# A change to a kernel

A Trainium2 kernel in Tile. Each change is traced through the code before it is run; then its result is given, and at the end why.

## The inputs

From the reference program:

~~~python
D_MODEL = 1024
BATCH = 1
SEQ = 1024
DEPTH = 1
GRID_W = 64
CTX_LEN = 256
EPS = 1e-6
CONV_W = 4
N_BRANCH = 3
S5_WIDTH = D_MODEL // 2
S5_GROUP = 16
S5_GROUPS = S5_WIDTH // S5_GROUP
S5_STATE = 64
M2_HEAD_DIM = 64
M2_INNER = D_MODEL
M2_HEADS = M2_INNER // M2_HEAD_DIM
M2_GROUPS = 4
M2_HPG = M2_HEADS // M2_GROUPS
M2_STATE = 64
M2_CHUNK = 128
M2_CONV_DIM = M2_INNER + 2 * M2_GROUPS * M2_STATE
LRU_WIDTH = D_MODEL // 2
LRU_BLOCKS = 8
LRU_BLOCK = LRU_WIDTH // LRU_BLOCKS
LRU_C = 8.0
N_EXPERTS = 16
CAPACITY = 2
D_EXPERT = D_MODEL
D_IN = S5_WIDTH + M2_INNER + M2_CONV_DIM + 2 * M2_HEADS + 2 * LRU_WIDTH + N_BRANCH * D_MODEL
kernel_name = 'hybrid_s5_ssd_rglru_ecmoe_diffusion'
~~~

## The kernel

This version passes the check below. Parts that the changes do not touch are left out, as marked.

~~~python
import math
from contextlib import ExitStack
import concourse.bass as bass
import concourse.tile as tile
from concourse import mybir
from concourse._compat import with_exitstack
F32 = mybir.dt.float32
F32R = mybir.dt.float32r
U32 = mybir.dt.uint32
I32 = mybir.dt.int32
AF = mybir.ActivationFunctionType
ALU = mybir.AluOpType
AX = mybir.AxisListType
PSUM = bass.MemoryType.PSUM
DRAM = bass.MemoryType.DRAM
P = 128
D = 1024
KC = 8
S = 1024
SC = 256
ST = S + SC
EPS = 1e-6
WPRI = 1500
T5B = 7
ERAW = 26
S5B = {"Pm": 1, "Gt": 2, "co": 1, "si": 1, "rho": 1, "M": 2}
TWO_PI = 2.0 * math.pi
INV_2PI = 1.0 / TWO_PI
MAGIC = 1.5 * 2.0 ** 23
RC1 = 6.28125
RC2 = TWO_PI - RC1
OFF_U, OFF_Z, OFF_XBC, OFF_DT, OFF_XL, OFF_GL, OFF_G = 0, 512, 1536, 3072, 3104, 3616, 4128
def dap(t, off, dims):
    return bass.AP(tensor=t.tensor, offset=t.offset + off, ap=[list(d) for d in dims])
@with_exitstack
def backbone(ctx: ExitStack, tc: tile.TileContext, I, out, dbg=None, stop=None):
    nc = tc.nc
    V, A, G, T, Y = nc.vector, nc.scalar, nc.gpsimd, nc.tensor, nc.sync
    def emit(name, t, dt=F32):
        if dbg is None:
            return
        shape = tuple(t.shape)
        o = nc.dram_tensor("dbg_" + name, shape, dt, kind="ExternalOutput").ap()
        Y.dma_start(o, t)
        dbg.append("dbg_" + name)
    cp = ctx.enter_context(tc.tile_pool(name="const", bufs=1))
    dr = ctx.enter_context(tc.tile_pool(name="dram", bufs=1, space=DRAM))
    wstack = ctx.enter_context(ExitStack())
    wp = wstack.enter_context(tc.tile_pool(name="wp", bufs=2))
    psstack = ctx.enter_context(ExitStack())
    psp = psstack.enter_context(tc.tile_pool(name="psp", bufs=1, space=PSUM, reuse_waits="tile"))
    bankh = [lambda nm: psp.tile([P, 512], F32, tag="b", name=nm, bufs=5)]
    def bank(name):
        return bankh[0](name)
    def pbank(name):
        return psp.tile([P, 512], F32, tag="pp", name=name, bufs=3)
    ident = cp.tile([P, P], F32, name="ident")
    jp = cp.tile([P, P], F32, name="jp")
    G.iota(jp, pattern=[[1, P]], base=0, channel_multiplier=-1, allow_small_or_imprecise_dtypes=True)
    V.tensor_scalar(ident, jp, 0.0, None, op0=ALU.is_equal)
    mle = cp.tile([P, P], F32, name="mle")
    V.tensor_scalar(mle, jp, 0.0, None, op0=ALU.is_ge)
    mge = cp.tile([P, P], F32, name="mge")
    V.tensor_scalar(mge, jp, 0.0, None, op0=ALU.is_le)
    ones = cp.tile([P, P], F32, name="ones")
    V.memset(ones, 1.0)
    epsc = cp.tile([P, 1], F32, name="epsc")
    V.memset(epsc, EPS)
    hstack = ExitStack()
    hp = hstack.enter_context(tc.tile_pool(name="hp", bufs=1))
    hxh = hp.tile([P, KC, S], F32R, name="hxh")
    hxl = hp.tile([P, KC, S], F32R, name="hxl")
    cstack = ExitStack()
    hcp = cstack.enter_context(tc.tile_pool(name="hcp", bufs=1, reuse_waits="tile"))
    hch = hcp.tile([P, KC, SC], F32R, name="hch")
    hcl = hcp.tile([P, KC, SC], F32R, name="hcl")
    pcols = cp.tile([P, P], F32, name="pcols")
    ccols = cp.tile([P, 64], F32, name="ccols")
    with tc.tile_pool(name="pq", bufs=1, reuse_waits="tile") as pq:
        prow = pq.tile([P, P], F32, name="prow")
        PC = {}
        at = 0
        G.memset(prow, 0.0)
        for nm, src, n in (("b_mod", I["b_mod"], 48), ("n1g", I["norm1_g"], 8), ("m2g", I["m2_norm_g"], 8),
                           ("m2cb", I["m2_conv_b"], 12), ("lcb", I["lru_conv_b"], 4),                            ("lba", I["lru_b_a"], 8), ("lbx", I["lru_b_x"], 8), ("llam", I["lru_lam"], 8)):
# ... lines 86 to 88 left out
        crow = pq.tile([64, P], F32, name="crow")
# ... lines 90 to 95 left out
        V.tensor_copy(ccols, pb[:, P:P + 64])
    def pc(nm, k):
        return pcols[:, PC[nm] + k:PC[nm] + k + 1]
    with tc.tile_pool(name="p0", bufs=1, reuse_waits="tile") as p0:
        craw = p0.tile([P, KC, 2], F32, name="craw")
        Y.dma_start(craw[:, :, 0], dap(I["c"], 0, [[KC, P], [1, KC]]))
        Y.dma_start(craw[:, :, 1], dap(I["c_ctx"], 0, [[KC, P], [1, KC]]))
        scc = cp.tile([P, KC, 2], F32, name="scc")
        A.activation(scc, craw, AF.Silu)
        ss = p0.tile([P, 10], F32, name="ss")
        xhT = [p0.tile([P, ST], F32, name=f"xhT{k}") for k in range(KC)]
        xts = []
        for i in range(10):
            xt = p0.tile([P, D], F32, tag="xt", name=f"xt{i}", bufs=5)
# ... lines 110 to 112 left out
            jk = p0.tile([P, D], mybir.dt.bfloat16, tag="jk", name=f"jk{i}", bufs=1)
            A.activation(jk, xt, AF.Square, accum_out=ss[:, i:i + 1])
            v = p0.tile([P, 4], F32, tag="v", name=f"v{i}", bufs=3)
# ... lines 116 to 134 left out
        pm = bank("pm")
        for j in range(KC):
            wm = p0.tile([P, 2048], F32, tag="wm", name=f"wm{j}", bufs=2)
# ... lines 138 to 140 left out
        mrow = p0.tile([2, 2048], F32, tag="wm", name="mrow", bufs=2)
# ... lines 142 to 148 left out
        modT = p0.tile([P, 16, 2], F32, name="modT")
        V.tensor_add(modT, pmt[:, 0:32].rearrange("p (k e) -> p k e", e=2),
                     pcols[:, PC["b_mod"]:PC["b_mod"] + 16][:, :, None].to_broadcast([P, 16, 2]))
        gs = p0.tile([P, 8, 2], F32, name="gs")
# ... lines 153 to 164 left out
    def load_w(src, ld, col, m, nk, nm):
        with tc.high_priority(offset=WPRI):
            raw = wp.tile([P, nk, m], F32, tag="raw", name="raw_" + nm, bufs=3)
            Y.dma_start(raw, dap(src, col, [[ld, P], [P * ld, nk], [1, m]]))
            hi = wp.tile([P, nk, m], F32R, tag="whi", name="whi_" + nm, bufs=2)
            lo = wp.tile([P, nk, m], F32R, tag="wlo", name="wlo_" + nm, bufs=2)
            A.copy(hi, raw)
            V.tensor_sub(lo, raw, hi.bitcast(F32))
        return hi, lo
    def mm3(ps, wh, wl, xh, xl, nk, first=True, last=True):
        for k in range(nk):
            T.matmul(ps, wh(k), xh(k), start=(first and k == 0), stop=False)
            T.matmul(ps, wh(k), xl(k), start=False, stop=False)
            T.matmul(ps, wl(k), xh(k), start=False, stop=(last and k == nk - 1))
    def proj(col, m, joint, nm, evac):
        hi, lo = load_w(I["w_in"], 7200, col, m, KC, nm)
        chunks = [(0, 512, hxh, hxl, 0), (512, 512, hxh, hxl, 512)]
        if joint:
            chunks.append((1024, 256, hch, hcl, 0))
        for (t0, n, xh, xl, s0) in chunks:
            ps = pbank(f"pj_{nm}_{t0}")
            mm3(ps[:m, :n], lambda k: hi[:, k, :], lambda k: lo[:, k, :], lambda k: xh[:, k, s0:s0 + n], lambda k: xl[:, k, s0:s0 + n], KC)
            with tc.high_priority(offset=WPRI):
                evac(ps, t0, n)
    s5_dram = dr.tile([4, P, S], F32, name="s5_dram")
    xcd = [dr.tile([P, 1283], F32, name=f"xcd{t}") for t in range(4)]
    gld = [dr.tile([P, S], F32, name=f"gld{t}") for t in range(4)]
    xbcd = [dr.tile([P, 2, S], F32, name=f"xbcd{t}") for t in range(4)]
    bcd = [dr.tile([P, 2, S], F32, name=f"bcd{t}") for t in range(4)]
    dt = cp.tile([P, 320], F32, name="dt")
    xed = dr.tile([10, P, 4, 512], F32, name="xed")
    btd = dr.tile([10, P, 256], F32, name="btd")
    szd = [dr.tile([P, 2, S], F32, name=f"szd{t}") for t in range(4)]
    dtb = cp.tile([32, 1], F32, name="dtb")
    Y.dma_start(dtb, dap(I["m2_dt_bias"], 0, [[1, 32], [1, 1]]))
    with tc.tile_pool(name="p1", bufs=1, reuse_waits="tile") as p1:
        NT = 19
        lam = p1.tile([P, 2, 32], F32, name="lam")
        pl = bank("pl")
        for e, nm in enumerate(("s5_lam_re", "s5_lam_im")):
            ln = p1.tile([32, 2, 64], F32, tag="ln", name=f"ln{e}", bufs=2)
# ... lines 206 to 208 left out
        step = p1.tile([P, 32], F32, name="step")
# ... lines 210 to 212 left out
        arai = p1.tile([P, 2, 32], F32, name="arai")
        V.tensor_mul(arai, lam, step[:, None, :].to_broadcast([P, 2, 32]))
        a8 = p1.tile([P, 2, 32], F32, name="a8")
        V.tensor_scalar(a8, arai, 8.0, None, op0=ALU.mult)
        nA = p1.tile([P, NT], F32, name="nA")
# ... lines 218 to 225 left out
        nJ = p1.tile([P, 160], F32, name="nJ")
# ... lines 227 to 230 left out
        pidx = p1.tile([64, 4], F32, name="pidx")
        G.iota(pidx[:, 0:1], pattern=[[1, 1]], base=0, channel_multiplier=1, allow_small_or_imprecise_dtypes=True)
        par = p1.tile([64, 2], F32, name="par")
# ... lines 234 to 238 left out
        eye16 = p1.tile([64, 16], F32, name="eye16")
        V.reduce_sum(eye16, ident[0:64, 0:64].rearrange("p (g o) -> p o g", o=16), axis=AX.X)
        d16 = p1.tile([64, 8], F32, name="d16")
        Y.dma_start(d16, dap(I["s5_d"], 0, [[1, 64], [64, 8]]))
        def sincos(ang, tmp, co, si):
            V.tensor_scalar(tmp, ang, INV_2PI, MAGIC, op0=ALU.mult, op1=ALU.add)
            V.tensor_scalar(tmp, tmp, MAGIC, None, op0=ALU.subtract)
            V.scalar_tensor_tensor(ang, tmp, -RC1, ang, op0=ALU.mult, op1=ALU.add)
            V.scalar_tensor_tensor(ang, tmp, -RC2, ang, op0=ALU.mult, op1=ALU.add)
            V.tensor_scalar(ang, ang, -math.pi, math.pi, op0=ALU.max, op1=ALU.min)
            A.activation(si, ang, AF.Sin)
            A.activation(tmp, ang, AF.Sin, scale=0.5)
            A.activation(tmp, tmp, AF.Square)
            V.tensor_scalar(co, tmp, -2.0, 1.0, op0=ALU.mult, op1=ALU.add)
        pw = p1.tile([P, 2, 32, NT], F32, name="pw")
        if True:
            shp = [P, 32, NT]
            q5 = lambda nm, n: p1.tile([P, 640], F32, tag="tt", name=nm, bufs=4)[:, 0:n]
            q4 = lambda nm, n: p1.tile([P, 512], F32, tag="td", name=nm, bufs=5)[:, 0:n]
# ... lines 258 to 283 left out
            cB = p1.tile([P, 3, 32, 16], F32, name="cB")
# ... lines 285 to 298 left out
            Cn = p1.tile([P, 2, 512], F32, name="Cn")
            for e, nm in enumerate(("s5_c_re", "s5_c_im")):
                cb_ = bank(f"cb{e}")
                for b in range(4):
                    ct_ = p1.tile([P, 2, 64], F32, tag="ln", name=f"cld{e}{b}", bufs=2)
# ... lines 304 to 307 left out
        ud = [dr.tile([P, 640], F32, name=f"ud{c}") for c in range(8)]
        yd = [dr.tile([P, 4, P], F32, name=f"yd{c}") for c in range(8)]
        def u_proj(ctile):
            u = p1.tile([P, 8, 160], F32, tag="ac", name=f"ush{ctile}", bufs=3)
            def ev(ps, t0, n):
                if t0 < S:
                    h = t0 // 512
                    A.copy(u[:, :, 32 + h:160:2], ps.rearrange("p (t w) -> p t w", w=64))
                else:
                    A.copy(u[:, :, 0:32], ps[:, :n].rearrange("p (c t) -> p t c", t=8))
            proj(OFF_U + ctile * P, P, True, f"u{ctile}", ev)
            for g in range(8):
                Y.dma_start(dap(ud[2 * ctile + g // 4], (g % 4) * 160 + 7 * 16 * 640, [[640, 16], [-16 * 640, 8], [1, 160]]), u[16 * g:16 * g + 16])
        rd = [dr.tile([64, 240], F32, name=f"rd{h}") for h in range(8)]
        st5 = {}
        def s5_tab(hb):
# ... lines 324 to 326 left out
            t5 = lambda nm, n=640: p1.tile([P, n], F32, tag="tt", name=f"{nm}{hb}", bufs=4)
# ... lines 328 to 330 left out
            co = p1.tile(sh3, F32, tag="co", name=f"co{hb}", bufs=S5B["co"])
            si = p1.tile(sh3, F32, tag="si", name=f"si{hb}", bufs=S5B["si"])
            V.tensor_mul(ang, a8[:, 1, gsl, None].to_broadcast(sh3), nJ[:, None, :].to_broadcast(sh3))
            sincos(ang, tmp, co, si)
            mc = p1.tile([P, 4, 32], F32, tag="mc", name=f"mc{hb}", bufs=1)
# ... lines 336 to 339 left out
            rho = p1.tile([P, 4, P], F32, tag="rho", name=f"rho{hb}", bufs=S5B["rho"])
            r8 = p1.tile([P, 4], F32, tag="r8", name=f"r8{hb}", bufs=2)
# ... lines 342 to 351 left out
            PT = [t5("pta"), t5("ptb")]
# ... lines 353 to 359 left out
            Pm = p1.tile([P, 2, 4, P], F32, tag="Pm", name=f"Pm{hb}", bufs=S5B["Pm"])
# ... lines 361 to 370 left out
            Gt = p1.tile([P, 2, 4, 144], F32, tag="Gt", name=f"Gt{hb}", bufs=S5B["Gt"])
# ... lines 372 to 389 left out
            rsb = p1.tile([64, 240], F32, tag="rsb", name=f"rsb{hb}", bufs=2)
# ... lines 391 to 399 left out
            M = p1.tile([P, 4, P], F32, tag="M", name=f"M{hb}", bufs=S5B["M"])
# ... lines 401 to 403 left out
        def s5_dat(hb):
            ctile, half = divmod(hb, 2)
            t5 = lambda nm, n=512: p1.tile([P, n], F32, tag="td", name=f"{nm}{hb}", bufs=5)
            co, si, rho, Pm, Gt, M = st5.pop(hb)
            U = p1.tile([P, 641], F32, tag="U", name=f"U{hb}", bufs=2)
# ... lines 409 to 414 left out
            fin = p1.tile([P, 2, 4], F32, tag="fin", name=f"fin{hb}", bufs=2)
            ta = p1.tile([P, 2, 4, 32], F32, tag="ta", name=f"ta{hb}", bufs=1)
# ... lines 417 to 434 left out
            W = [t5("wa"), t5("wb")]
# ... lines 436 to 461 left out
            ys = p1.tile([P, 4, P], F32, tag="td", name=f"ys{hb}", bufs=5)
            A.copy(ys, yp)
            Y.dma_start(yd[hb], ys)
            if half == 1:
                yl = p1.tile([P, 8, P], F32, tag="ac", name=f"yl{ctile}", bufs=3)
                for g in range(8):
                    Y.dma_start(yl[16 * g:16 * g + 16], dap(yd[2 * ctile + g // 4], (g % 4) * P, [[512, 16], [16 * 512, 8], [1, P]]))
                yn = p1.tile([P, S], F32, tag="ac", name=f"yn{ctile}", bufs=3)
                A.activation(yn.rearrange("p (h t w) -> p t w h", h=2, t=8), yl.rearrange("p t (w h) -> p t w h", h=2), AF.Gelu_apprx_tanh)
                Y.dma_start(s5_dram[ctile], yn)
        def conv_proj(col, wcol, bias, nm, func, dst, tok=None):
            xp = p1.tile([P, 1286], F32, tag="xp", name="xp_" + nm, bufs=2)
            G.memset(xp[:, 0:2], 0.0)
            G.memset(xp[:, 1026:1029], 0.0)
            G.memset(xp[:, 1285:1286], 0.0)
            def ev(ps, t0, n):
                o = 2 + t0 if t0 < S else 1029
                A.copy(xp[:, o:o + n], ps[:, :n])
            proj(col, P, True, nm, ev)
            ac = p1.tile([P, 1283], F32, tag="ac", name="ac_" + nm, bufs=3)
# ... lines 482 to 492 left out
            for (c0, n) in ((8, 2), (0, 4), (4, 4)):
# ... lines 494 to 497 left out
                ts_ = p1.tile([P, 512], F32, tag="td", name=f"ts_{nm}{c0}", bufs=5)
# ... lines 499 to 504 left out
        def xl_task(t):
            conv_proj(OFF_XL + t * P, lambda k: ccols[:, 48 + 4 * k + t:49 + 4 * k + t], pc("lcb", t), f"xl{t}", None, lambda ac: Y.dma_start(xcd[t], ac))
        def gl_task(t):
            def ev(ps, t0, n):
                gt = p1.tile([P, 512], F32, tag="td", name=f"gt{t}_{t0}", bufs=5)
                A.activation(gt, ps, AF.Gelu_apprx_tanh)
                Y.dma_start(gld[t][:, t0:t0 + n], gt)
            proj(OFF_GL + t * P, P, False, f"gl{t}", ev)
        def xb_store(t, ac):
            if t < 8:
                Y.dma_start(xbcd[t // 2][:, t % 2, :], ac[:, 0:S])
                return
            for gg in range(2):
                for cpy in range(2):
                    Y.dma_start(bcd[2 * (t % 2) + gg][64 * cpy:64 * cpy + 64, (t - 8) // 2, :], ac[64 * gg:64 * gg + 64, 0:S])
        def xb_task(t):
            conv_proj(OFF_XBC + t * P, lambda k: ccols[:, 12 * k + t:12 * k + t + 1], pc("m2cb", t), f"xb{t}", AF.Silu, lambda ac: xb_store(t, ac), t)
        def dt_task():
            dtT = p1.tile([32, ST], F32, tag="ac", name="dtT", bufs=3)
            def dt_ev(ps, t0, n):
                A.activation(dtT[:, t0:t0 + n], ps[:32, :n], AF.Identity, bias=dtb)
            proj(OFF_DT, 32, True, "dt", dt_ev)
            pd = bank("pd")
            for c in range(10):
                T.transpose(pd[:, c * 32:c * 32 + 32], dtT[:, c * P:(c + 1) * P], ident[:32, :32])
            V.tensor_copy(dt, pd[:, 0:320])
        tasks = [lambda t=t: xb_task(t) for t in (8, 10, 0, 1, 2, 3, 9, 11, 4, 5, 6, 7)]
        tasks += [lambda t=t: xl_task(t) for t in range(4)] + [lambda t=t: gl_task(t) for t in range(4)]
        s5_tab(0)
        for ctile in range(4):
            u_proj(ctile)
        dt_task()
        for hb in range(8):
            if hb < 7:
                s5_tab(hb + 1)
            s5_dat(hb)
            n = 3 if hb < 4 else 2
            for _ in range(n):
                if tasks:
                    tasks.pop(0)()
        for t in tasks:
            t()
    if dbg is not None:
        emit("s5", s5_dram)
    cstack.close()
    def softplus(x, n, pool, nm):
        t = [pool.tile([P, n], F32, tag=f"sp{q}", name=f"sp{q}_{nm}", bufs=1) for q in range(3)]
        A.activation(t[0], x, AF.Abs)
        A.activation(t[0], t[0], AF.Exp, scale=-1.0)
        V.tensor_scalar(t[1], t[0], 2.0, None, op0=ALU.add)
        V.reciprocal(t[1], t[1])
        V.tensor_mul(t[0], t[0], t[1])
        V.tensor_mul(t[1], t[0], t[0])
        V.tensor_scalar(t[2], t[1], 1.0 / 15.0, None, op0=ALU.mult)
        for q in (13, 11, 9, 7, 5, 3):
            V.scalar_tensor_tensor(t[2], t[2], 1.0 / q, t[1], op0=ALU.add, op1=ALU.mult)
        V.scalar_tensor_tensor(t[2], t[2], 1.0, t[0], op0=ALU.add, op1=ALU.mult)
        V.tensor_scalar(t[1], x, 0.0, None, op0=ALU.max)
        V.scalar_tensor_tensor(x, t[2], 2.0, t[1], op0=ALU.mult, op1=ALU.add)
    lru_dram = dr.tile([4, P, S], F32, name="lru_dram")
    modd = dr.tile([4, D], F32, name="modd")
    m2_dram = [dr.tile([P, 2, S], F32, name=f"m2_dram{g}") for g in range(4)]
    rowsd = dr.tile([4, 2, 4, S], F32, name="rowsd")
    rbd = dr.tile([1, S], F32, name="rbd")
    with tc.tile_pool(name="p2", bufs=1, reuse_waits="tile") as p2:
        n3 = [P, 10, 2, 16]
        softplus(dt, 320, p2, "d")
        dtv = dt.rearrange("p (c d h) -> p c d h", c=10, d=2)
        arow = p2.tile([P, 32], F32, name="arow")
        Y.dma_start(arow, dap(I["m2_a_log"], 0, [[0, P], [1, 32]]))
        A.activation(arow, arow, AF.Exp)
        la = p2.tile(n3, F32, name="la")
        V.scalar_tensor_tensor(la.rearrange("p c d h -> p c (d h)"), dt.rearrange("p (c e) -> p c e", c=10), -1.0,
                               arow[:, None, :].to_broadcast([P, 10, 32]), op0=ALU.mult, op1=ALU.mult)
        lf = la.rearrange("p c d h -> p (c d h)")
        pA = bank("pA")
        T.matmul(pA[:, 0:320], mle, lf, start=True, stop=True)
        pT = bank("pT")
        T.matmul(pT[:, 0:320], ones, lf, start=True, stop=True)
        pB = bank("pB")
        T.matmul(pB[:, 0:320], mge, lf, start=True, stop=True)
        XA = p2.tile(n3, F32, name="XA")
        for d, pp_ in ((0, pA), (1, pB)):
            V.tensor_copy(XA[:, :, d], pp_[:, 0:320].rearrange("p (c d h) -> p c d h", c=10, d=2)[:, :, d])
        At = p2.tile(n3, F32, name="At")
        V.tensor_copy(At.rearrange("p c d h -> p (c d h)"), pT[:, 0:320])
        dtd = p2.tile(n3, F32, name="dtd")
        V.tensor_sub(dtd, At, XA)
        V.tensor_scalar(dtd, dtd, 0.0, None, op0=ALU.min)
        A.activation(dtd, dtd, AF.Exp)
        V.tensor_mul(dtd, dtd, dtv)
        decS = p2.tile([P, 10, 16], F32, name="decS")
        A.activation(decS[0:64, 0:2], At[0:64, 8:10, 0], AF.Exp)
# ... lines 598 to 600 left out
        rw = p2.tile([32, S], F32, tag="Sn", name="rw", bufs=2)
        for h in range(2):
            pr_ = bank(f"prw{h}")
            for q in range(4):
                T.transpose(pr_[0:32, q * P:(q + 1) * P], XA[:, 4 * h + q].rearrange("p d h -> p (d h)"), ident)
            V.tensor_copy(rw[:, h * 512:(h + 1) * 512], pr_[0:32, :])
        for d in range(2):
            Y.dma_start(dap(rowsd, d * 4 * S, [[8 * S, 4], [S, 4], [1, S]]), rw[16 * d:16 * d + 16])
        Dc = p2.tile([P, 8], F32, name="Dc")
        for hh in range(2):
            Y.dma_start(Dc[64 * hh:64 * hh + 64, :], dap(I["m2_d"], hh, [[0, 64], [2, 8]]))
        ssum = p2.tile([P, S], F32, name="ssum")
        cf = lambda k: (8, 9)[k] if k < 2 else k - 2
        cb = lambda k: (9, 8)[k] if k < 2 else 9 - k
        def states():
            Sp = None
            v16 = lambda t: t.rearrange("p (h e) -> p h e", h=16)
            for k in range(9):
                st = [bank(f"st{k}_{q}") for q in range(2)]
                for d, c in ((0, cf(k)), (1, cb(k))):
                    xk = p2.tile([P, 1280], F32, tag="xk", name=f"xk{k}{d}", bufs=3)
                    Y.dma_start(xk[:, 0:D].rearrange("p (g e) -> p g e", g=4), xed[c][:, :, 0:256])
                    Y.dma_start(xk[:, D:D + 256], btd[c])
                    xd = p2.tile([P, D], F32, tag="xd", name=f"xd{k}{d}", bufs=2)
                    G.tensor_mul(v16(xd), v16(xk[:, 0:D]), dtd[:, c, d, :, None].to_broadcast([P, 16, 64]))
                    for g in range(4):
                        T.matmul(st[g // 2][64 * d:64 * d + 64, (g % 2) * 256:(g % 2 + 1) * 256],
                                 xk[:, D + 64 * g:D + 64 * g + 64], xd[:, 256 * g:256 * g + 256], start=True, stop=True)
                Sn = p2.tile([P, D], F32, tag="Sn", name=f"Sn{k}", bufs=2)
                if k > 0:
                    V.tensor_mul(v16(Sn), v16(Sp), decS[:, k, :, None].to_broadcast([P, 16, 64]))
                for q in range(2):
                    sl = slice(q * 512, (q + 1) * 512)
                    if k == 0:
                        V.tensor_copy(Sn[:, sl], st[q])
                    else:
                        V.tensor_add(Sn[:, sl], Sn[:, sl], st[q])
                if k > 0:
                    Y.dma_start(xed[cf(k + 1)][0:64, :, 256:512], Sn[0:64].rearrange("p (g e) -> p g e", g=4))
                    Y.dma_start(xed[cb(k + 1)][64:128, :, 256:512], Sn[64:128].rearrange("p (g e) -> p g e", g=4))
                Sp = Sn
        def z_task(t):
            def ev(ps, t0, n):
                zt = p2.tile([P, 512], F32, tag="zt", name=f"zt{t}{t0}", bufs=2)
                A.activation(zt, ps, AF.Silu)
                Y.dma_start(szd[t // 2][:, t % 2, t0:t0 + n], zt)
            proj(OFF_Z + t * P, P, False, f"z{t}", ev)
        yps = {}
        def chunk(g, c):
            q0 = c * P
            xe = p2.tile([P, 512], F32, tag="xe", name=f"xe{g}{c}", bufs=3)
            Y.dma_start(xe, xed[c][:, g, :])
            bc_ = p2.tile([P, 2, P], F32, tag="bc", name=f"bc{g}{c}", bufs=3)
            Y.dma_start(bc_, bcd[g][:, :, q0:q0 + P])
            Bc, Cd = bc_[0:64, 0, :], bc_[:, 1, :]
            rowb = p2.tile([P, 2, 4, P], F32, tag="rowb", name=f"rowb{g}{c}", bufs=3)
            Y.dma_start(rowb.rearrange("p d h q -> p (d h) q"), dap(rowsd, g * 8 * S + q0, [[0, P], [S, 8], [1, P]]))
            dec = p2.tile([P, 4, P], F32, tag="dec", name=f"dec{g}{c}", bufs=2)
            for d in range(2):
                A.activation(dec[64 * d:64 * d + 64], rowb[64 * d:64 * d + 64, d], AF.Exp)
            pcb = bank(f"pcb{g}{c}")
            T.matmul(pcb[:, 0:P], Bc, Cd[0:64, :], start=True, stop=True)
            CB = p2.tile([P, 2, P], F32, tag="CB", name=f"CB{g}{c}", bufs=2)
            V.tensor_mul(CB[:, 0], pcb[:, 0:P], mle)
            V.tensor_mul(CB[:, 1], pcb[:, 0:P], mge)
            for d in range(2):
                for h in range(4):
                    V.tensor_scalar(rowb[:, d, h], rowb[:, d, h], XA[:, c, d, 4 * g + h:4 * g + h + 1], 0.0, op0=ALU.subtract, op1=ALU.min)
            A.activation(rowb, rowb, AF.Exp)
            for d in range(2):
                for h in range(4):
                    V.scalar_tensor_tensor(rowb[:, d, h], rowb[:, d, h], dtv[:, c, d, 4 * g + h:4 * g + h + 1], CB[:, d], op0=ALU.mult, op1=ALU.mult)
            G.tensor_mul(dec, dec, Cd[:, None, :].to_broadcast([P, 4, P]))
            if c % 4 == 0:
                for t in range(2):
                    yps[t] = bank(f"yps{g}{c}{t}")
            for t in range(2):
                for hh in range(2):
                    h = 2 * t + hh
                    o_ = yps[t][64 * hh:64 * hh + 64, (c % 4) * P:(c % 4 + 1) * P]
                    xh_ = xe[:, h * 64:(h + 1) * 64]
                    T.matmul(o_, xh_, rowb[:, 0, h], start=True, stop=False)
                    T.matmul(o_, xh_, rowb[:, 1, h], start=False, stop=False)
                    T.matmul(o_, xe[:, 256 + h * 64:256 + (h + 1) * 64], dec[:, h], start=False, stop=True)
            if c % 4 == 3:
                cs = slice((c // 4) * 512, (c // 4 + 1) * 512)
                xq = p2.tile([P, 2, 512], F32, tag="xq", name=f"xq{g}{c}", bufs=1)
                Y.dma_start(xq, xbcd[g][:, :, cs])
                zq = p2.tile([P, 2, 512], F32, tag="zq", name=f"zq{g}{c}", bufs=1)
                Y.dma_start(zq, szd[g][:, :, cs])
                for t in range(2):
                    tt = 2 * g + t
                    V.scalar_tensor_tensor(xq[:, t], xq[:, t], Dc[:, tt:tt + 1], yps[t], op0=ALU.mult, op1=ALU.add)
                    V.tensor_mul(xq[:, t], xq[:, t], zq[:, t])
                    if tt == 0:
                        A.activation(ssum[:, cs], xq[:, t], AF.Square)
                    else:
                        A.activation(zq[:, t], xq[:, t], AF.Square)
                        G.tensor_add(ssum[:, cs], ssum[:, cs], zq[:, t])
                Y.dma_start(m2_dram[g][:, :, cs], xq)
        def mod_task(half):
            pm = bank(f"pm2_{half}")
            for j in range(KC):
                for q in range(2):
                    wm = p2.tile([P, 1024], F32, tag="wm2", name=f"wm{half}{j}{q}", bufs=2)
                    Y.dma_start(wm, dap(I["w_mod"], j * 6 * D + 2 * D + half * 2 * D + q * D, [[KC * 6 * D, P], [1, 1024]]))
                    for n in range(2):
                        r = 32 * (2 * q + n)
                        T.matmul(pm[r:r + 1, :], scc[:, j, 0:1], wm[:, n * 512:(n + 1) * 512], start=(j == 0), stop=(j == KC - 1))
            for n in range(4):
                mr = p2.tile([P, 512], F32, tag="mr", name=f"mr{half}{n}", bufs=1)
                r = slice(32 * n, 32 * n + 1)
                Y.dma_start(mr[r], dap(I["b_mod"], 2 * D + half * 2 * D + n * 512, [[1, 1], [1, 512]]))
                V.tensor_add(mr[r], mr[r], pm[r, :])
                Y.dma_start(dap(modd, half * 2 * D + n * 512, [[1, 1], [1, 512]]), mr[r])
        states()
        z_task(0)
        z_task(1)
        mod_task(0)
        for g in range(4):
            for c in range(8):
                chunk(g, c)
                if c in (1, 4) and g < 3:
                    z_task(2 * g + 2 + (c == 4))
            if g == 1:
                mod_task(1)
        rbc = p2.tile([P, S], F32, tag="xd", name="rbc", bufs=2)
        for h in range(2):
            pr_ = bank(f"rb{h}")
            T.matmul(pr_, ones, ssum[:, h * 512:(h + 1) * 512], start=True, stop=True)
            sl = rbc[:, h * 512:(h + 1) * 512]
            V.tensor_scalar(sl, pr_, 1.0 / D, EPS, op0=ALU.mult, op1=ALU.add)
        A.activation(rbc, rbc, AF.Sqrt)
        V.reciprocal(rbc, rbc)
        Y.dma_start(rbd, rbc[0:1, :])
    if dbg is not None:
        [emit(f"m2{g}", m2_dram[g]) for g in range(4)]; emit("rbc", rbd)
    if stop == "p2":
        hstack.close()
        return
    mgd = [dr.tile([KC, P, S], F32, name=f"mgd{i}") for i in range(2)]
    mstack = ExitStack()
    def load_y(pool, src, n, scale=None):
        hi, lo = [], []
        for k in range(n):
            raw = pool.tile([P, S], F32, tag="mg", name="yraw", bufs=2)
            Y.dma_start(raw, src[k])
            if scale is not None:
                V.tensor_scalar(raw, raw, scale(k), None, op0=ALU.mult)
            a = pool.tile([P, S], F32R, name=f"yhi{k}")
            b = pool.tile([P, S], F32R, name=f"ylo{k}")
            A.copy(a, raw)
            V.tensor_sub(b, raw, a.bitcast(F32))
            hi.append(a)
            lo.append(b)
        return hi, lo
    def sigm(pool, ps, nm):
        t = pool.tile([P, 512], F32, tag="sg", name=nm, bufs=3)
        A.activation(t, ps, AF.Sigmoid)
        return t
    def branch(pool, src, n, w, wcols, gate, nm, prev, done, scale=None, rbc=None, hook=None):
        hi, lo = load_y(pool, src, n, scale)
        for d in range(KC):
            if hook is not None:
                hook(d)
            ws = [load_w(w, wcols, c0 + d * P, P, n, f"{nm}{d}_{c0}") for c0 in range(0, wcols, D)]
            gw = load_w(I["w_in"], 7200, OFF_G + gate * D + d * P, P, KC, f"{nm}g{d}")
            mg = pool.tile([P, S], F32, tag="mg", name=f"mg{nm}{d}", bufs=2)
            if prev is not None:
                Y.dma_start(mg, prev[d])
            for h in range(2):
                sl = slice(h * 512, (h + 1) * 512)
                po = []
                for q, (wh, wl) in enumerate(ws):
                    ps = bank(f"bo{nm}{d}{h}{q}")
                    mm3(ps, lambda k: wh[:, k, :], lambda k: wl[:, k, :], lambda k: hi[k][:, sl], lambda k: lo[k][:, sl], n)
                    po.append(ps)
                pg = pbank(f"bg{nm}{d}{h}")
                mm3(pg, lambda k: gw[0][:, k, :], lambda k: gw[1][:, k, :], lambda k: hxh[:, k, sl], lambda k: hxl[:, k, sl], KC)
                with tc.high_priority(offset=WPRI):
                    sg = sigm(pool, pg, "sgg")
                    if len(po) == 2:
                        s2 = sigm(pool, po[1], "sgl")
                        V.tensor_mul(s2, s2, po[0])
                        V.tensor_mul(mg[:, sl], s2, sg)
                    else:
                        if rbc is not None:
                            G.tensor_mul(sg, sg, rbc[:, sl])
                        V.tensor_mul(sg, sg, po[0])
                        V.tensor_add(mg[:, sl], mg[:, sl], sg)
            done(d, mg)
    with tc.tile_pool(name="p3a", bufs=1, reuse_waits="tile") as p3a:
        lsp = p3a.tile([P, 8], F32, name="lsp")
        V.tensor_scalar(lsp, pcols[:, PC["llam"]:PC["llam"] + 8], -1.0, None, op0=ALU.mult)
        softplus(lsp, 8, p3a, "l")
        lsc = p3a.tile([P, 2, 8], F32, name="lsc")
        V.tensor_scalar(lsc[:, 0], lsp, -8.0, None, op0=ALU.mult)
        V.tensor_scalar(lsc[:, 1], lsp, 8.0, None, op0=ALU.mult)
        SQE = math.sqrt(EPS)
        def lru_tile(t):
            lt = lambda nm, b=1: p3a.tile([P, 1283], F32, tag=nm, name=f"{nm}{t}", bufs=b)
            xc = lt("lxc")
            Y.dma_start(xc, xcd[t])
            lw = p3a.tile([P, 2, 2, P], F32, tag="lw", name=f"lw{t}", bufs=1)
            G.memset(lw, 0.0)
            for e, nm in enumerate(("lru_w_a", "lru_w_x")):
                for hh in range(2):
                    Y.dma_start(lw[64 * hh:64 * hh + 64, e, :, 64 * hh:64 * hh + 64],
                                dap(I[nm], (2 * t + hh) * 4096, [[64, 64], [8 * 4096, 2], [1, 64]]))
            hs = None
            for d in range(2):
                r, ig = lt("lr"), lt("li")
                G.memset(r[:, 1024:1027], 0.0)
                G.memset(ig[:, 1024:1027], 0.0)
                for e, (dst, bn) in enumerate(((r, "lba"), (ig, "lbx"))):
                    for (t0, n) in ((0, 512), (512, 512), (1027, 256)):
                        ps = bank(f"lps{t}{d}{e}{t0}")
                        T.matmul(ps[:, :n], lw[:, e, d, :], xc[:, t0:t0 + n], start=True, stop=True)
                        A.activation(dst[:, t0:t0 + n], ps[:, :n], AF.Sigmoid, bias=pc(bn, 4 * d + t))
                a, q = lt("la"), lt("lq")
                A.activation(a, r, AF.Exp, scale=lsc[:, 0, 4 * d + t:4 * d + t + 1])
                A.activation(r, r, AF.Tanh, scale=lsc[:, 1, 4 * d + t:4 * d + t + 1])
                V.tensor_mul(q, a, a)
                V.scalar_tensor_tensor(q, q, 1.0, r, op0=ALU.add, op1=ALU.mult)
                A.activation(q, q, AF.Sqrt)
                V.tensor_mul(ig, ig, xc)
                V.scalar_tensor_tensor(ig, q, SQE, ig, op0=ALU.max, op1=ALU.mult)
                if d == 0:
                    V.tensor_tensor_scan(q[:, 1027:1283], a[:, 1027:1283], ig[:, 1027:1283], 0.0, op0=ALU.mult, op1=ALU.add)
                    hs = p3a.tile([P, S], F32, tag="lh", name=f"lh{t}", bufs=1)
                    V.tensor_tensor_scan(hs, a[:, 0:S], ig[:, 0:S], q[:, 1282:1283], op0=ALU.mult, op1=ALU.add)
                else:
                    V.tensor_tensor_scan(q[:, 1027:1283][:, ::-1], a[:, 1027:1283][:, ::-1], ig[:, 1027:1283][:, ::-1], 0.0, op0=ALU.mult, op1=ALU.add)
                    V.tensor_tensor_scan(q[:, 0:S][:, ::-1], a[:, 0:S][:, ::-1], ig[:, 0:S][:, ::-1], q[:, 1027:1028], op0=ALU.mult, op1=ALU.add)
                    V.tensor_add(hs, hs, q[:, 0:S])
                    gl = a[:, 0:S]
                    Y.dma_start(gl, gld[t])
                    V.tensor_mul(hs, hs, gl)
                    Y.dma_start(lru_dram[t], hs)
        branch(p3a, s5_dram, 4, I["s5_w_glu"], 2 * D, 0, "s", None, lambda d, mg: Y.dma_start(mgd[0][d], mg),
               hook=lambda d: lru_tile(d // 2) if d % 2 == 0 else None)
    if dbg is not None:
        emit("lru", lru_dram)
    with tc.tile_pool(name="p3b", bufs=1, reuse_waits="tile") as p3b:
        rbc = p3b.tile([P, S], F32, name="rbc3")
        Y.dma_start(rbc, dap(rbd, 0, [[0, P], [1, S]]))
        branch(p3b, [m2_dram[k // 2][:, k % 2, :] for k in range(8)], 8, I["m2_w_out"], D, 1, "m", mgd[0], lambda d, mg: Y.dma_start(mgd[1][d], mg), scale=lambda k: pc("m2g", k), rbc=rbc)
    mp = tc.alloc_tile_pool(name="mp", bufs=1, reuse_waits="tile", side="right")
    ms = []
    def mdone(d, mg):
        a = mp.tile([P, S], F32R, name=f"mhi{d}")
        b = mp.tile([P, S], F32R, name=f"mlo{d}")
        A.copy(a, mg)
        V.tensor_sub(b, mg, a.bitcast(F32))
        ms.append((a, b))
        if dbg is not None:
            emit(f"merged{d}", mg)
    with tc.tile_pool(name="p3c", bufs=1, reuse_waits="tile") as p3c:
        branch(p3c, lru_dram, 4, I["lru_w_out"], D, 2, "l", mgd[1], mdone)
    hstack.close()
    wstack.close()
    accd = dr.tile([S, D], F32, name="accd")
    h2d = dr.tile([S, D], F32, name="h2d")
    rp = ctx.enter_context(tc.tile_pool(name="rp", bufs=1, reuse_waits="tile"))
    affT = rp.tile([16, S], F32, name="affT")
    def rstd_of(ssq, v):
        V.tensor_scalar(v[:, 0:1], ssq, 1.0 / D, EPS, op0=ALU.mult, op1=ALU.add)
        A.activation(v[:, 1:2], v[:, 0:1], AF.Sqrt)
        V.reciprocal(v[:, 2:3], v[:, 1:2])
        V.tensor_mul(v[:, 3:4], v[:, 2:3], v[:, 2:3])
        V.tensor_mul(v[:, 3:4], v[:, 3:4], v[:, 0:1])
        V.tensor_scalar(v[:, 3:4], v[:, 3:4], -0.5, 1.5, op0=ALU.mult, op1=ALU.add)
        V.tensor_mul(v[:, 2:3], v[:, 2:3], v[:, 3:4])
        return v[:, 2:3]
    with tc.tile_pool(name="p4", bufs=1, reuse_waits="tile") as p4:
        def split4(src, nm):
            raw = p4.tile([P, D], F32, tag="raw4", name="r_" + nm, bufs=3)
            Y.dma_start(raw, src)
            a = p4.tile([P, D], F32R, tag="hl4", name="h_" + nm, bufs=16)
            b = p4.tile([P, D], F32R, tag="hl4", name="l_" + nm, bufs=16)
            A.copy(a, raw)
            V.tensor_sub(b, raw, a.bitcast(F32))
            return a, b
        wo = []
        for k in range(KC):
            wo.append(split4(dap(I["w_o"], k * P * D, [[D, P], [1, D]]), f"wo{k}"))
        bc = {}
        for nm, r in (("m2", 0), ("m3", 1), ("m4", 2)):
            t = p4.tile([P, D], F32, name="bc_" + nm)
            Y.dma_start(t, dap(modd, r * D, [[0, P], [1, D]]))
            bc[nm] = t
        g2 = p4.tile([P, D], F32, tag="raw4", name="g2", bufs=3)
        Y.dma_start(g2, dap(I["norm2_g"], 0, [[0, P], [1, D]]))
        V.scalar_tensor_tensor(bc["m4"], bc["m4"], 1.0, g2, op0=ALU.add, op1=ALU.mult)
        wr = p4.tile([P, KC, 16], F32, name="wr")
        Y.dma_start(wr, dap(I["moe_w_router"], 0, [[16, P], [16 * P, KC], [1, 16]]))
        for i in range(8):
            xr = p4.tile([P, D], F32, tag="xr", name=f"xr{i}", bufs=2)
            xi = p4.tile([P, D], F32, tag="raw4", name=f"xi{i}", bufs=3)
# ... lines 900 to 909 left out
            v = p4.tile([P, 5], F32, tag="v4", name=f"v4{i}", bufs=2)
            h2 = p4.tile([P, D], F32, tag="h2", name=f"h2{i}", bufs=2)
# ... lines 912 to 916 left out
            h2T = p4.tile([P, D], F32, tag="h2T", name=f"h2T{i}", bufs=1)
# ... lines 918 to 926 left out
            sm = p4.tile([P, 20], F32, tag="sm", name=f"sm{i}", bufs=2)
# ... lines 928 to 937 left out
    wts = rp.tile([16, P], F32, name="wts")
    idu = rp.tile([16, P], U32, name="idu")
    idf = rp.tile([16, P], F32, name="idf")
    idx = rp.tile([P, 16], I32, name="idx")
    wtT = rp.tile([P, 16], F32, name="wtT")
    for r in range(16):
        sl = slice(8 * r, 8 * r + 8)
# ... lines 945 to 957 left out
    with tc.tile_pool(name="p5", bufs=1, reuse_waits="tile") as p5:
        m5 = p5.tile([P, D], F32, name="m5")
        Y.dma_start(m5, dap(modd, 3 * D, [[0, P], [1, D]]))
        fg = p5.tile([P, D], F32, name="fg")
        Y.dma_start(fg, dap(I["final_norm_g"], 0, [[0, P], [1, D]]))
        def wload(src, e, j, nm):
            raw = p5.tile([P, D], F32, tag="eraw", name=f"er_{nm}{e}_{j}", bufs=ERAW)
            Y.dma_start(raw, dap(src, e * D * D + j * D, [[KC * D, P], [1, D]]))
            a = p5.tile([P, D], F32R, tag="ehi", name=f"eh_{nm}{e}_{j}", bufs=4)
            b = p5.tile([P, D], F32R, tag="elo", name=f"el_{nm}{e}_{j}", bufs=4)
            A.copy(a, raw)
            (G if j % 4 == 3 else V).tensor_sub(b, raw, a.bitcast(F32))
            return a, b
        def tsplit(src, nm):
            a = p5.tile([P, KC, P], F32R, tag="thi", name="th_" + nm, bufs=2)
            b = p5.tile([P, KC, P], F32R, tag="tlo", name="tl_" + nm, bufs=2)
            sv = src.rearrange("s (p j) -> s j p", j=KC)
            for n in range(2):
                tb = bank(f"tb_{nm}{n}")
                for q in range(4):
                    T.transpose(tb[:, q * P:(q + 1) * P], sv[:, 4 * n + q, :], ident)
                tv = tb.rearrange("p (q s) -> p q s", q=4)
                A.copy(a[:, 4 * n:4 * n + 4], tv)
                V.tensor_sub(b[:, 4 * n:4 * n + 4], tv, a[:, 4 * n:4 * n + 4].bitcast(F32))
            return a, b
        def mm_e(pss, X, src, e, nm):
            for j in range(KC):
                a, b = wload(src, e, j, nm)
                for n in range(2):
                    sl = slice(n * 512, (n + 1) * 512)
                    T.matmul(pss[n], X[0][:, j, :], a[:, sl], start=(j == 0), stop=False)
                    T.matmul(pss[n], X[1][:, j, :], a[:, sl], start=False, stop=False)
                    T.matmul(pss[n], X[0][:, j, :], b[:, sl], start=False, stop=(j == KC - 1))
        def stage_a(e):
            xs = p5.tile([P, D], F32, tag="xs", name=f"xs{e}", bufs=2)
            G.indirect_dma_start(out=xs, out_offset=None, in_=h2d[:, :],
                                 in_offset=bass.IndirectOffsetOnAxis(ap=idx[:, e:e + 1], axis=0))
            X = tsplit(xs, f"x{e}")
            h1 = [psp5.tile([P, 512], F32, tag="h1", name=f"h1_{e}{n}", bufs=2) for n in range(2)]
            mm_e(h1, X, I["moe_w1"], e, "w1")
            h3 = [psp5.tile([P, 512], F32, tag="h3", name=f"h3_{e}{n}", bufs=2) for n in range(2)]
            mm_e(h3, X, I["moe_w3"], e, "w3")
            hid = p5.tile([P, D], F32, tag="hid", name=f"hid{e}", bufs=2)
# ... lines 1001 to 1005 left out
        def stage_b(e, hid):
            X = tsplit(hid, f"h{e}")
            py = [psp5.tile([P, 512], F32, tag="py", name=f"py_{e}{n}", bufs=2) for n in range(2)]
            mm_e(py, X, I["moe_w2"], e, "w2")
            ys = p5.tile([P, D], F32, tag="ysm", name=f"ysm{e}", bufs=2)
            for n in range(2):
                sl = slice(n * 512, (n + 1) * 512)
                V.scalar_tensor_tensor(ys[:, sl], py[n], wtT[:, e:e + 1], m5[:, sl], op0=ALU.mult, op1=ALU.mult)
            G.indirect_dma_start(out=accd[:, :], out_offset=bass.IndirectOffsetOnAxis(ap=idx[:, e:e + 1], axis=0),
                                 in_=ys, in_offset=None, compute_op=ALU.add)
        psstack.close()
        psp5 = tc.alloc_tile_pool(name="psp5", bufs=1, space=PSUM, reuse_waits="tile")
        bankh[0] = lambda nm: psp5.tile([P, 512], F32, tag="tb", name=nm, bufs=2)
        prev = None
# ... lines 1020 to 1026 left out
        for i in range(8):
            t = p5.tile([P, D], F32, tag="eraw", name=f"fx{i}", bufs=ERAW)
            Y.dma_start(t, accd[i * P:(i + 1) * P, :])
            o = p5.tile([P, D], F32, tag="xs", name=f"fo{i}", bufs=2)
            v = p5.tile([P, 5], F32, tag="v5", name=f"v5{i}", bufs=4)
# ... lines 1032 to 1035 left out
_INS = ['x', 'c', 'ctx', 'c_ctx', 'w_mod', 'b_mod', 'norm1_g', 'norm2_g', 'w_in', 's5_lam_re', 's5_lam_im', 's5_log_step', 's5_b_re', 's5_b_im', 's5_c_re', 's5_c_im', 's5_d', 's5_w_glu', 'm2_conv_w', 'm2_conv_b', 'm2_dt_bias', 'm2_a_log', 'm2_d', 'm2_norm_g', 'm2_w_out', 'lru_conv_w', 'lru_conv_b', 'lru_w_a', 'lru_b_a', 'lru_w_x', 'lru_b_x', 'lru_lam', 'lru_w_out', 'w_o', 'moe_w_router', 'moe_w1', 'moe_w3', 'moe_w2', 'final_norm_g']
def build(inputs, dbg=None, stop=None):
# ... lines 1038 to 1040 left out
    arrays, I = {}, {}
    for name in _INS:
        a = np.ascontiguousarray(inputs[name])
        arrays[f"in_{name}_dram"] = a
        I[name] = nc.dram_tensor(f"in_{name}_dram", a.shape, mybir.dt.from_np(a.dtype), kind="ExternalInput").ap()
    out = nc.dram_tensor("out_0_dram", (1, S, D), F32, kind="ExternalOutput").ap()
    with tile.TileContext(nc, schedule_with_timeline_sim=True) as tc:
        backbone(tc, I, out, dbg=dbg, stop=stop)
    return nc, arrays
def kernel(**inputs):
    from concourse.bass_utils import run_bass_kernel_spmd
    nc, arrays = build(inputs)
    r = run_bass_kernel_spmd(nc, [arrays], core_ids=[0])
    return r.results[0]["out_0_dram"]
~~~

## The check

Each version is built for the chip and then run in the instruction-level simulator with its race detector on. The run must end, and the outputs must be finite and agree with the reference within bounds. A version can fail by a data race, a semaphore race, a deadlock, NaN or inf, wrong values, a read of memory that it has not written, or a refusal by the build. The simulator fills memory that was never written with NaN and refuses most reads of bytes that still belong to an earlier tile. Tile gives a tile its slot at its first write; tiles of one tag take their slots in the order in which the code first writes them, while other ready work may be reordered; a deadlock over slots is found when the kernel is built.

## Change 1, to the kernel above

~~~diff
--- before.py
+++ after.py
@@ -23,6 +23,8 @@
 WPRI = 1500
 T5B = 7
 ERAW = 26
+LHI, LLO = 80.0, -300.0
+FMIN = 1.2e-38
 S5B = {"Pm": 1, "Gt": 2, "co": 1, "si": 1, "rho": 1, "M": 2}
 TWO_PI = 2.0 * math.pi
 INV_2PI = 1.0 / TWO_PI
@@ -566,6 +568,7 @@
     m2_dram = [dr.tile([P, 2, S], F32, name=f"m2_dram{g}") for g in range(4)]
     rowsd = dr.tile([4, 2, 4, S], F32, name="rowsd")
     rbd = dr.tile([1, S], F32, name="rbd")
+    gmd = [dr.tile([P, S], F32, name=f"gmd{d}") for d in range(KC)]
     with tc.tile_pool(name="p2", bufs=1, reuse_waits="tile") as p2:
         n3 = [P, 10, 2, 16]
         softplus(dt, 320, p2, "d")
@@ -586,6 +589,14 @@
         XA = p2.tile(n3, F32, name="XA")
         for d, pp_ in ((0, pA), (1, pB)):
             V.tensor_copy(XA[:, :, d], pp_[:, 0:320].rearrange("p (c d h) -> p c d h", c=10, d=2)[:, :, d])
+        XL = p2.tile(n3, F32, name="XL")
+        xlf = XL.rearrange("p c d h -> p (c d h)")
+        V.tensor_scalar(xlf, dt, FMIN, None, op0=ALU.max)
+        A.activation(xlf, xlf, AF.Ln)
+        V.tensor_sub(XL, XA, XL)
+        lim = p2.tile([P, 2, P], F32, name="lim")
+        for d, m in enumerate((mle, mge)):
+            V.tensor_scalar(lim[:, d], m, LHI - LLO, LLO, op0=ALU.mult, op1=ALU.add)
         At = p2.tile(n3, F32, name="At")
         V.tensor_copy(At.rearrange("p c d h -> p (c d h)"), pT[:, 0:320])
         dtd = p2.tile(n3, F32, name="dtd")
@@ -641,10 +652,16 @@
                 Sp = Sn
         def z_task(t):
             def ev(ps, t0, n):
-                zt = p2.tile([P, 512], F32, tag="zt", name=f"zt{t}{t0}", bufs=2)
+                zt = p2.tile([P, 512], F32, tag="zt", name=f"zt{t}{t0}", bufs=3)
                 A.activation(zt, ps, AF.Silu)
                 Y.dma_start(szd[t // 2][:, t % 2, t0:t0 + n], zt)
             proj(OFF_Z + t * P, P, False, f"z{t}", ev)
+        def gate_task(d):
+            def ev(ps, t0, n):
+                zt = p2.tile([P, 512], F32, tag="zt", name=f"gz{d}{t0}", bufs=3)
+                A.activation(zt, ps, AF.Sigmoid)
+                Y.dma_start(gmd[d][:, t0:t0 + n], zt)
+            proj(OFF_G + D + d * P, P, False, f"gm{d}", ev)
         yps = {}
         def chunk(g, c):
             q0 = c * P
@@ -660,16 +677,12 @@
                 A.activation(dec[64 * d:64 * d + 64], rowb[64 * d:64 * d + 64, d], AF.Exp)
             pcb = bank(f"pcb{g}{c}")
             T.matmul(pcb[:, 0:P], Bc, Cd[0:64, :], start=True, stop=True)
-            CB = p2.tile([P, 2, P], F32, tag="CB", name=f"CB{g}{c}", bufs=2)
-            V.tensor_mul(CB[:, 0], pcb[:, 0:P], mle)
-            V.tensor_mul(CB[:, 1], pcb[:, 0:P], mge)
             for d in range(2):
                 for h in range(4):
-                    V.tensor_scalar(rowb[:, d, h], rowb[:, d, h], XA[:, c, d, 4 * g + h:4 * g + h + 1], 0.0, op0=ALU.subtract, op1=ALU.min)
+                    V.scalar_tensor_tensor(rowb[:, d, h], rowb[:, d, h], XL[:, c, d, 4 * g + h:4 * g + h + 1], lim[:, d], op0=ALU.subtract, op1=ALU.min)
             A.activation(rowb, rowb, AF.Exp)
-            for d in range(2):
-                for h in range(4):
-                    V.scalar_tensor_tensor(rowb[:, d, h], rowb[:, d, h], dtv[:, c, d, 4 * g + h:4 * g + h + 1], CB[:, d], op0=ALU.mult, op1=ALU.mult)
+            G.tensor_add(rowb[:, 0], rowb[:, 0], rowb[:, 1])
+            V.tensor_mul(rowb[:, 0], rowb[:, 0], pcb[:, None, 0:P].to_broadcast([P, 4, P]))
             G.tensor_mul(dec, dec, Cd[:, None, :].to_broadcast([P, 4, P]))
             if c % 4 == 0:
                 for t in range(2):
@@ -680,7 +693,6 @@
                     o_ = yps[t][64 * hh:64 * hh + 64, (c % 4) * P:(c % 4 + 1) * P]
                     xh_ = xe[:, h * 64:(h + 1) * 64]
                     T.matmul(o_, xh_, rowb[:, 0, h], start=True, stop=False)
-                    T.matmul(o_, xh_, rowb[:, 1, h], start=False, stop=False)
                     T.matmul(o_, xe[:, 256 + h * 64:256 + (h + 1) * 64], dec[:, h], start=False, stop=True)
             if c % 4 == 3:
                 cs = slice((c // 4) * 512, (c // 4 + 1) * 512)
@@ -698,32 +710,18 @@
                         A.activation(zq[:, t], xq[:, t], AF.Square)
                         G.tensor_add(ssum[:, cs], ssum[:, cs], zq[:, t])
                 Y.dma_start(m2_dram[g][:, :, cs], xq)
-        def mod_task(half):
-            pm = bank(f"pm2_{half}")
-            for j in range(KC):
-                for q in range(2):
-                    wm = p2.tile([P, 1024], F32, tag="wm2", name=f"wm{half}{j}{q}", bufs=2)
-                    Y.dma_start(wm, dap(I["w_mod"], j * 6 * D + 2 * D + half * 2 * D + q * D, [[KC * 6 * D, P], [1, 1024]]))
-                    for n in range(2):
-                        r = 32 * (2 * q + n)
-                        T.matmul(pm[r:r + 1, :], scc[:, j, 0:1], wm[:, n * 512:(n + 1) * 512], start=(j == 0), stop=(j == KC - 1))
-            for n in range(4):
-                mr = p2.tile([P, 512], F32, tag="mr", name=f"mr{half}{n}", bufs=1)
-                r = slice(32 * n, 32 * n + 1)
-                Y.dma_start(mr[r], dap(I["b_mod"], 2 * D + half * 2 * D + n * 512, [[1, 1], [1, 512]]))
-                V.tensor_add(mr[r], mr[r], pm[r, :])
-                Y.dma_start(dap(modd, half * 2 * D + n * 512, [[1, 1], [1, 512]]), mr[r])
         states()
         z_task(0)
         z_task(1)
-        mod_task(0)
+        fill = []
+        for g in range(3):
+            fill += [lambda t=2 * g + 2: z_task(t), lambda d=2 * g: gate_task(d), lambda t=2 * g + 3: z_task(t), lambda d=2 * g + 1: gate_task(d)]
+        fill += [lambda: gate_task(6), lambda: gate_task(7)]
         for g in range(4):
             for c in range(8):
                 chunk(g, c)
-                if c in (1, 4) and g < 3:
-                    z_task(2 * g + 2 + (c == 4))
-            if g == 1:
-                mod_task(1)
+                if c % 2 == 0 and fill:
+                    fill.pop(0)()
         rbc = p2.tile([P, S], F32, tag="xd", name="rbc", bufs=2)
         for h in range(2):
             pr_ = bank(f"rb{h}")
@@ -758,13 +756,17 @@
         t = pool.tile([P, 512], F32, tag="sg", name=nm, bufs=3)
         A.activation(t, ps, AF.Sigmoid)
         return t
-    def branch(pool, src, n, w, wcols, gate, nm, prev, done, scale=None, rbc=None, hook=None):
+    def branch(pool, src, n, w, wcols, gate, nm, prev, done, scale=None, rbc=None, hook=None, gsrc=None):
         hi, lo = load_y(pool, src, n, scale)
         for d in range(KC):
             if hook is not None:
                 hook(d)
             ws = [load_w(w, wcols, c0 + d * P, P, n, f"{nm}{d}_{c0}") for c0 in range(0, wcols, D)]
-            gw = load_w(I["w_in"], 7200, OFF_G + gate * D + d * P, P, KC, f"{nm}g{d}")
+            if gsrc is None:
+                gw = load_w(I["w_in"], 7200, OFF_G + gate * D + d * P, P, KC, f"{nm}g{d}")
+            else:
+                gt = pool.tile([P, S], F32, tag="gt", name=f"gt{nm}{d}", bufs=2)
+                Y.dma_start(gt, gsrc[d])
             mg = pool.tile([P, S], F32, tag="mg", name=f"mg{nm}{d}", bufs=2)
             if prev is not None:
                 Y.dma_start(mg, prev[d])
@@ -775,10 +777,11 @@
                     ps = bank(f"bo{nm}{d}{h}{q}")
                     mm3(ps, lambda k: wh[:, k, :], lambda k: wl[:, k, :], lambda k: hi[k][:, sl], lambda k: lo[k][:, sl], n)
                     po.append(ps)
-                pg = pbank(f"bg{nm}{d}{h}")
-                mm3(pg, lambda k: gw[0][:, k, :], lambda k: gw[1][:, k, :], lambda k: hxh[:, k, sl], lambda k: hxl[:, k, sl], KC)
+                if gsrc is None:
+                    pg = pbank(f"bg{nm}{d}{h}")
+                    mm3(pg, lambda k: gw[0][:, k, :], lambda k: gw[1][:, k, :], lambda k: hxh[:, k, sl], lambda k: hxl[:, k, sl], KC)
                 with tc.high_priority(offset=WPRI):
-                    sg = sigm(pool, pg, "sgg")
+                    sg = sigm(pool, pg, "sgg") if gsrc is None else gt[:, sl]
                     if len(po) == 2:
                         s2 = sigm(pool, po[1], "sgl")
                         V.tensor_mul(s2, s2, po[0])
@@ -844,7 +847,23 @@
     with tc.tile_pool(name="p3b", bufs=1, reuse_waits="tile") as p3b:
         rbc = p3b.tile([P, S], F32, name="rbc3")
         Y.dma_start(rbc, dap(rbd, 0, [[0, P], [1, S]]))
-        branch(p3b, [m2_dram[k // 2][:, k % 2, :] for k in range(8)], 8, I["m2_w_out"], D, 1, "m", mgd[0], lambda d, mg: Y.dma_start(mgd[1][d], mg), scale=lambda k: pc("m2g", k), rbc=rbc)
+        pmr = [pbank(f"pmr{q}") for q in range(2)]
+        def mod_part(j):
+            for q in range(2):
+                wm = p3b.tile([P, 2048], F32, tag="wm2", name=f"wm{j}{q}", bufs=2)
+                Y.dma_start(wm, dap(I["w_mod"], j * 6 * D + 2 * D + q * 2 * D, [[KC * 6 * D, P], [1, 2048]]))
+                for n in range(4):
+                    T.matmul(pmr[q][32 * n:32 * n + 1, :], scc[:, j, 0:1], wm[:, n * 512:(n + 1) * 512], start=(j == 0), stop=(j == KC - 1))
+            if j < KC - 1:
+                return
+            for q in range(2):
+                for n in range(4):
+                    mr = p3b.tile([P, 512], F32, tag="mr", name=f"mr{q}{n}", bufs=1)
+                    r = slice(32 * n, 32 * n + 1)
+                    Y.dma_start(mr[r], dap(I["b_mod"], 2 * D + q * 2 * D + n * 512, [[1, 1], [1, 512]]))
+                    V.tensor_add(mr[r], mr[r], pmr[q][r, :])
+                    Y.dma_start(dap(modd, q * 2 * D + n * 512, [[1, 1], [1, 512]]), mr[r])
+        branch(p3b, [m2_dram[k // 2][:, k % 2, :] for k in range(8)], 8, I["m2_w_out"], D, 1, "m", mgd[0], lambda d, mg: Y.dma_start(mgd[1][d], mg), scale=lambda k: pc("m2g", k), rbc=rbc, hook=mod_part, gsrc=gmd)
     mp = tc.alloc_tile_pool(name="mp", bufs=1, reuse_waits="tile", side="right")
     ms = []
     def mdone(d, mg):
~~~

### Trace

1. The diff, hunk by hunk.
- Constants `LHI, LLO = 80.0, -300.0` and `FMIN = 1.2e-38`.
- `gmd`: eight DRAM tiles [128,1024].
- p2 gains `XL` [128,10,2,16] and `lim` [128,2,128].
- Tag `zt` goes from 2 to 3 bufs; `gate_task` is added, using tag `pp` in PSUM and tag `zt`.
- `chunk`: `CB` goes; the subtract uses `XL` and `lim`; a GpSimd add and a Vector multiply by `pcb` replace the eight products; one matmul goes.
- `mod_task` leaves p2; a `fill` list schedules the z and gate tasks.
- `branch` gets `gsrc`, tag `gt` with 2 bufs.
- p3b gets `pmr` (two `pp` banks), tags `wm2` (2 x 8 KiB) and `mr`, and `hook=mod_part, gsrc=gmd`.

2. `XL`. `V.tensor_scalar(xlf, dt, FMIN, None, op0=ALU.max)` writes all 320 columns from `dt`, which `softplus(dt, 320, p2, "d")` has finished. 1.2e-38 lies above the smallest normal 1.1755e-38, so `Ln` sees a positive normal number and gives at least about -87.3. `V.tensor_sub(XL, XA, XL)` then holds XA - ln dt. `XA` has both directions copied before it and is not altered, so `rowsd` and `dtd` keep their meaning. No log of zero arises.

3. `lim`. A mask of 1 gives 380 - 300 = 80; a mask of 0 gives -300. Both masks are in `cp`. `mle[s,q]` is 1 for q >= s, and `pA = mle.T @ lf` is the sum over k <= q. For q >= s, A_q - A_s is at most 0 apart from rounding, because `la` is negative. `mge` with `pB` is the mirror case. Inside the mask the exponent is A_q - A_s + ln dt, far below 80 for an ordinary dt. Outside it, the min gives -300 or less, and exp is 0 in fp32. Could a large positive A_q - A_s outside the mask overflow? The min runs before `A.activation(rowb, rowb, AF.Exp)`, so it cannot.

4. Algebra of the new weights. Before: the sum over d of exp(A_q - A_s) * dt_s * CB * mask_d, through two matmuls with the same `xh_`. Now: exp(A_q - A_s + ln dt_s), zero off the mask, added over d, times `pcb`. On the diagonal q = s both masks are 1, and both versions count both directions. The surviving matmul on `rowb[:, 0, h]` has start=True, the `dec` one stop=True, so the group is complete. The old `min(...,0)` inside the mask removed only rounding noise.

5. Operands and order in `chunk`. `scalar_tensor_tensor` takes `rowb`, a [128,1] `XL` scalar and `lim[:, d]`, shape [128,128], all SBUF from partition 0. The same-quadrant warning for two SBUF inputs is met. `G.tensor_add(rowb[:, 0], rowb[:, 0], rowb[:, 1])` is all SBUF, legal for GpSimd. `V.tensor_mul(rowb[:, 0], rowb[:, 0], pcb[:, None, 0:P]...)` has one PSUM input, within the limit of one tensor input from PSUM that the Trainium skill's PSUM page gives. `dec` reads `rowb` through Exp ahead of the first in-place subtract; Tile tracks that write-after-read, and the GpSimd-to-Vector dependency gets its semaphore.

6. Does the longer life of `pcb` close a slot cycle? Tag `b` has 5 slots. At g=0, c=4 the old `yps` pair holds 2, `pcb04` 1, the new pair 2: five. `pcb05` comes after them and needs one slot. `pcb04` is freed by the Vector multiply, which needs only Exp and the GpSimd add, neither of which needs a bank. The old pair is freed by the c=3 evacuation, already issued in order. No cycle.

7. `fill`. It has 3*4 + 2 = 14 entries. Even c gives 4 calls per g, 16 in all, so the list is emptied. g=0: z2, gate0, z3, gate1. g=1: z4, gate2, z5, gate3. g=2: z6, gate4, z7, gate5. g=3: gate6 at c=0, gate7 at c=2. `szd[g]` is first read at c=3 of group g: szd[1] needs z2 and z3, issued in g=0; szd[3] needs z6 and z7, issued in g=2. Default arguments bind t and d at creation, so late binding does no harm.

8. Gate content. `proj(OFF_G + D + d * P, ...)` equals the old `OFF_G + gate * D + d * P` with gate=1. Chunks t0=0 and 512 fill all of `gmd[d][:, 0:1024]`. `hxh` and `hxl` stay until `hstack.close()`. `gt` in p3b loads `gsrc[d]` whole; the RAW through DRAM is on pool tiles, which Tile tracks. For h=0 and 1, `gt[:, sl]` is scaled by `rbc` on disjoint halves, multiplied by `po[0]` and added to `mg`. That matches the old path; `len(po)` is 1 because wcols = D. Branches "s" and "l" leave gsrc None and keep `gw` and `pg`.

9. `pmr` banks. Tag `pp` has 3 slots and two are held from j=0 to j=7. Within p3b no other `pbank` occurs, because gsrc skips it. In p3a the `bg` banks come earlier and are freed by sigmoids. In p3c the first `bg` may take the third slot and later ones take it again once it is freed or wait for `pmr`, whose last reads come before p3c in code and need nothing from p3c. No deadlock.

10. Accumulation in `pmr`. Rows 0, 32, 64, 96 lie in four different quadrants, each group with its own start at j=0. The Trainium skill's PSUM page says `first_mm` clears the bank in the written quadrants only and groups in different quadrants are independent. The other matmuls between j=0 and j=7 go to `bo` banks. Each `pmr[q][32n]` takes eight accumulations and is then read by Vector, ordered by Tile.

11. Addresses. q=0 covers columns 2D..4D-1, q=1 4D..6D-1; row p*8+j matches `scc[:, j]`. `modd` gets q*2D + n*512, the last 3584..4095 of 4096. `b_mod` ends at 6D. `hook(d)` runs for 0..7, so the j=7 part writes `modd` before p4 reads it. `mr[r]` is DMA-written before the add, and just that row is read.

12. Space. p2 gains 1.25 + 1 + 2 KiB and loses 2 (CB), 8 (wm2) and 2 (mr): it shrinks. p3b: rbc 4, yhi/ylo 64, mg 8, gt 8, wm2 16, mr 2 = 102 KiB. With hp 64, wp 28 and about 5 of constants this is near 199 KiB, below about 208. `mp` is allocated after p3b has closed.

13. Rounding. Could XA - ln dt lose digits that matter at the expert selection? The diagonal exponent used to be exactly 0; now its error is about half an ulp of |XA|: near 4e-6 at |XA| = 100, 6e-5 at 1400. Off-diagonal terms already carried such errors. The ranges of `m2_a_log` and dt are not printed, so a flipped token at a capacity border stays a small possibility. The accuracy of `Ln` in the simulator is also not stated.

14. Weighing. No race, slot cycle, unwritten read, illegal operand or space fault follows from the printed lines. The riskiest new access is the pair of long-lived `pmr` banks, closed by `if gsrc is None:` around `pbank` and by the separate quadrants. The remaining doubt is the rounding of step 13. The forecast is a pass, with wrong values the likeliest alternative.

Verdict before the run: it passes the check (chance of passing: 86 in 100).

### Result

The version passed the check.

## Why change 1 passed

A near version produced NaN or inf:

~~~text
NonfiniteError: dt.float32@rowb00_5041_set:[[1024, 128], [1, 1024]]_acted has 56216 nonfinite elements, 42.889404296875%
~~~

From that version to this one:

~~~diff
--- before.py
+++ after.py
@@ -24,5 +24,5 @@
 T5B = 7
 ERAW = 26
-FMAX = 3.0e38
+LHI, LLO = 80.0, -300.0
 FMIN = 1.2e-38
 S5B = {"Pm": 1, "Gt": 2, "co": 1, "si": 1, "rho": 1, "M": 2}
@@ -595,4 +595,7 @@
         A.activation(xlf, xlf, AF.Ln)
         V.tensor_sub(XL, XA, XL)
+        lim = p2.tile([P, 2, P], F32, name="lim")
+        for d, m in enumerate((mle, mge)):
+            V.tensor_scalar(lim[:, d], m, LHI - LLO, LLO, op0=ALU.mult, op1=ALU.add)
         At = p2.tile(n3, F32, name="At")
         V.tensor_copy(At.rearrange("p c d h -> p (c d h)"), pT[:, 0:320])
@@ -675,12 +678,10 @@
             pcb = bank(f"pcb{g}{c}")
             T.matmul(pcb[:, 0:P], Bc, Cd[0:64, :], start=True, stop=True)
-            CB = p2.tile([P, 2, P], F32, tag="CB", name=f"CB{g}{c}", bufs=2)
-            V.tensor_mul(CB[:, 0], pcb[:, 0:P], mle)
-            V.tensor_mul(CB[:, 1], pcb[:, 0:P], mge)
-            V.tensor_sub(rowb, rowb, XL[:, c, :, 4 * g:4 * g + 4, None].to_broadcast([P, 2, 4, P]))
+            for d in range(2):
+                for h in range(4):
+                    V.scalar_tensor_tensor(rowb[:, d, h], rowb[:, d, h], XL[:, c, d, 4 * g + h:4 * g + h + 1], lim[:, d], op0=ALU.subtract, op1=ALU.min)
             A.activation(rowb, rowb, AF.Exp)
-            for d in range(2):
-                V.scalar_tensor_tensor(rowb[:, d], rowb[:, d], FMAX, CB[:, d, None, :].to_broadcast([P, 4, P]), op0=ALU.min, op1=ALU.mult)
             G.tensor_add(rowb[:, 0], rowb[:, 0], rowb[:, 1])
+            V.tensor_mul(rowb[:, 0], rowb[:, 0], pcb[:, None, 0:P].to_broadcast([P, 4, P]))
             G.tensor_mul(dec, dec, Cd[:, None, :].to_broadcast([P, 4, P]))
             if c % 4 == 0:
~~~

The place most easily broken is the single `A.activation(rowb, rowb, AF.Exp)`. The mask is no longer a later product with `CB`, but with or without such a product exponents off the mask must be bounded before Exp, since this check rejects an infinity even if later lines would cancel it. There A_q - A_s is positive and can be large. The line that holds is `V.scalar_tensor_tensor(... XL[...], lim[:, d], op0=ALU.subtract, op1=ALU.min)`: `lim` is 80 where the mask is 1 and -300 where it is 0, so Exp is finite inside and 0 outside.

The near version subtracted with `V.tensor_sub(rowb, rowb, XL[...])` and no bound. It applied `FMAX` and the mask `CB` only after Exp. Its message names `rowb00` and `acted`, with 56216 nonfinite of 128 x 1024 = 131072 elements, 42.89 %. The off-mask share is 127/256, 49.6 %, so most of those elements likely overflowed. The later min with `FMAX` and product with a zero could likely have hidden the infinities in the result, but the run stopped at the nonfinite values that the Exp itself wrote. That it does so is read from the message, which names the activation's result; the check's text lists only NaN or inf as a failure. What a chip gives for the near version is not run.

The trace in hindsight. The forecast was right. Step 3 decided it: "The min runs before `A.activation(rowb, rowb, AF.Exp)`, so it cannot" overflow, which is what the near version lacked. The recounts hold: 380 - 300 = 80, 14 `fill` entries against 16 calls, 102 KiB in p3b, `modd` ending at 4095, half an ulp near 4e-6 at 100 and 6e-5 at 1400. Step 14 ranks the `pmr` banks as riskiest, while the near version shows the exponent bound was the fragile place. The result settles the doubt of step 13 on rounding and on `Ln` for the test's inputs only. No step rests on left-out lines.

To carry over. When a mask moves from a product after Exp into the exponent, or a clamp before Exp is removed, check that the bound is applied before Exp for the masked-out elements too, since this check rejects an infinity even if later lines would cancel it.
